# A change to a kernel

A Trainium2 kernel in raw Bass. Each change is traced through the code before it is run; then its result is given, and at the end why.

## The inputs

From the reference program:

~~~python
D_MODEL = 1024
BATCH = 1
SEQ = 512
DEPTH = 1
DEC_BATCH = 8
DEC_SEQ = 1
PAST_LEN = 4096
PAGE_SIZE = 128
MIX_WIDTH = D_MODEL
POOL_WIDTH = MIX_WIDTH // 2
POOL_GROUPS = 4
POOL_GROUP_DIM = POOL_WIDTH // POOL_GROUPS
POOL_WINDOWS = (2, 4, 8, 16)
POOL_BUF = max(POOL_WINDOWS) - 1
MLSTM_WIDTH = MIX_WIDTH - POOL_WIDTH
MLSTM_HEADS = 4
MLSTM_HEAD_DIM = MLSTM_WIDTH // MLSTM_HEADS
MLSTM_CHUNK = 64
N_MEM = 256
CA_HEADS = 4
CA_HEAD_DIM = D_MODEL // CA_HEADS
N_GROUPS = 4
EXPERTS_PER_GROUP = 4
N_EXPERTS = N_GROUPS * EXPERTS_PER_GROUP
TOP_K = 2
D_EXPERT = D_MODEL // 4
ALPHA = (2 * DEPTH) ** 0.25
BETA = (8 * DEPTH) ** -0.25
LN_EPS = 1e-5
GATE_OFF = POOL_WIDTH + 4 * MLSTM_WIDTH
IN_COLS = GATE_OFF + 2 * MLSTM_HEADS
kernel_name = "hymba_pool_mlstm_memxattn_hmoe_step"
F32 = jnp.float32
~~~

The reference program's inputs, by name, type and shape:

~~~text
x_prompt: float32 [1, 512, 1024]
x_sample: float32 [8, 1, 1024]
mem_prompt: float32 [1, 256, 1024]
cache_pool: float32 [1, 8, 15, 512]
state_mlstm_C: float32 [1, 8, 4, 128, 128]
state_mlstm_n: float32 [1, 8, 4, 128]
state_mlstm_m: float32 [1, 8, 4]
cache_mem_k: float32 [1, 8, 256, 4, 256]
cache_mem_v: float32 [1, 8, 256, 4, 256]
emb_ln_g: float32 [1024]
emb_ln_b: float32 [1024]
w_in: float32 [1, 1024, 2568]
b_i: float32 [1, 4]
b_f: float32 [1, 4]
pool_w: float32 [1, 4, 128, 128]
pool_scale: float32 [1, 512]
mlstm_norm_g: float32 [1, 512]
w_out: float32 [1, 1024, 1024]
ln1_g: float32 [1, 1024]
ln1_b: float32 [1, 1024]
ca_wq: float32 [1, 1024, 1024]
ca_wk: float32 [1, 1024, 1024]
ca_wv: float32 [1, 1024, 1024]
ca_wo: float32 [1, 1024, 1024]
ln2_g: float32 [1, 1024]
ln2_b: float32 [1, 1024]
w_gr: float32 [1, 1024, 4]
b_gr: float32 [1, 4]
w_er: float32 [1, 1024, 16]
b_er: float32 [1, 16]
w_gate: float32 [1, 16, 1024, 256]
w_up: float32 [1, 16, 1024, 256]
w_down: float32 [1, 16, 256, 1024]
ln3_g: float32 [1, 1024]
ln3_b: float32 [1, 1024]
~~~

## The kernel

This version passes the check below. Parts that the changes do not touch are left out, as marked.

~~~python
import numpy as np
import concourse.bass as bass
from concourse import mybir
from contextlib import ExitStack
F32 = mybir.dt.float32
BF16 = mybir.dt.bfloat16
U32 = mybir.dt.uint32
I32 = mybir.dt.int32
ALU = mybir.AluOpType
ACT = mybir.ActivationFunctionType
AX = mybir.AxisListType.X
D = 1024
NP_, NS = 512, 8
NTOK = NP_ + NS
NT = 5
TR = NTOK // NT
LAST = NP_ - (NT - 1) * TR
KC = D // 128
H, HD = 4, 128
PW = 512
NPOOL = 15
NM = 256
CE = 256
NE, NG, EG = 16, 4, 4
# ... lines 25 to 30 stand in the diff
LW = 3
ALPHA = 2.0 ** 0.25
LN_EPS = 1e-5
GRP = [(0, 3 * TR), (3 * TR, 2 * TR)]
COLS = 316
PADC = 16
# ... lines 37 to 49 left out
def layer_kernel(nc, a, o):
    (o_xp, o_xs, o_ppool, o_pC, o_pn, o_pm, o_pmk, o_pmv, o_spool, o_sC, o_sn, o_sm) = o
    ctx = ExitStack()
    with ctx:
        def sb(name, shape, dt=F32):
            return ctx.enter_context(nc.sbuf_tensor(name, shape, dt))
        def sem(name):
            return ctx.enter_context(nc.semaphore(name))
        def dram(name, shape, dt=F32):
            return nc.dram_tensor(name, shape, dt, kind="Internal").ap()
        qk_d = dram("qk_d", [NS, 1024])
        swc_d = dram("swc_d", [NS, H])
# ... lines 62 to 68 stand in the diff
        wring = sb("wring", [128, WR, KC, 512])
        con = sb("con", [128, COLS])
        gb = sb("gb", [128, 2, D])
        mkT = sb("mkT", [128, KC, NM])
        mv = sb("mv", [128, 2, D])
        poolw = sb("poolw", [128, 4, 128])
# ... lines 75 to 98 left out
        uw = PADC + NTOK
# ... lines 100 to 108 left out
        earlier = lambda b: BUF[:b].count(BUF[b])
# ... lines 110 to 113 left out
        tokz = view(15854, LW * NE * R // 128, "p (j e w) -> p j e w", e=NE, w=LW)
# ... lines 115 to 123 left out
        paT = view(10464, 4160, "p (h m c) -> p h m c", h=4, m=2)
        Er = view(14830, 1024, "p (s m) -> p s m", s=4)
        qb = xT.rearrange("p k c -> p (k c)")[:, 0:4 * D].rearrange("p (s d) -> p s d", d=D)
        paz = view(14830, 2048, "p (m r c) -> p m r c", m=2, r=32)
        ctxT = mixT
        dnr = view(0, 6144, "p (s f d) -> p s f d", s=3, f=2)
# ... lines 130 to 152 left out
        lists = smp[0:C, 1056:1056 + LW * NE].rearrange("p (e w) -> p e w", w=LW)
        list1 = smp[0:C, 1106:1106 + LW]
        gate3 = smp[0:C, 1110:1113]
# ... lines 156 to 160 left out
        act_full, act_free, dve_full, dve_free = sem("act_full"), sem("act_free"), sem("dve_full"), sem("dve_free")
# ... lines 162 to 166 left out
        blk_in = [sem(f"blk_in{i}") for i in range(WR)]
# ... lines 168 to 184 left out
        sq2_out, kq_done = sem("sq2_out"), sem("kq_done")
        qb_in = [sem(f"qb_in{i}") for i in range(4)]
# ... lines 187 to 193 left out
        xg_in = [sem(f"xg_in{i}") for i in range(3)]
        dn_in = [sem(f"dn_in{i}") for i in range(3)]
# ... lines 196 to 198 left out
        y_out = [sem(f"y_out{i}") for i in range(3)]
# ... lines 200 to 203 left out
        xa_ready, tok_ready, gate_set = sem("xa_ready"), sem("tok_ready"), sem("gate_set")
# ... lines 205 to 207 left out
        at, used = {}, {}
# ... lines 209 to 221 left out
        gate_w = a["w_gate"][0].rearrange("e (p k) f -> p e k f", p=128)
        up_w = a["w_up"][0].rearrange("e (p k) f -> p e k f", p=128)
        gu_ring = wring.rearrange("p s k c -> p s (k c)").rearrange("p s (g k f) -> p s g k f", g=2, k=KC)
        down_w = a["w_down"][0].rearrange("e (f p) d -> p e f d", p=128)
        one_expert = lambda w, e: w[:, bass.ds(e, 1)].rearrange("p one k f -> p (one k) f")
# ... lines 227 to 237 left out
        def _(pe):
            na, nd = [0], [0]
            def bank_a():
                k = na[0]
                na[0] += 1
                if k >= 3:
                    pe.wait_ge(act_free, k - 2)
                return RING_A[k % 3]
            def bank_d():
                k = nd[0]
                nd[0] += 1
                if k >= 3:
                    pe.wait_ge(dve_free, k - 2)
                return RING_D[k % 3]
# ... lines 252 to 352 left out
            def scores(h):
# ... lines 354 to 364 left out
                last.then_inc(dve_full, 1)
                bk = bank_d()
                nc.tensor.transpose(bk[0:LAST, 0:128], kT[:, h, 4 * TR:NP_], ident).then_inc(dve_full, 1)
                at["keys", h] = nd[0]
            def numerators(h):
                for j in range(NT):
# ... lines 371 to 377 left out
                    last.then_inc(act_full, 1)
                at["numerators", h] = na[0]
            def state(h):
                pe.wait_ge(dve_free, at["keys", h])
# ... lines 382 to 388 left out
                last.then_inc(dve_full, 1)
                at["state", h] = nd[0]
            def transpose_heads(h, bk=None):
# ... lines 392 to 396 left out
                last.then_inc(dve_full, 1)
                at.setdefault(("heads", h), nd[0])
            def transpose_last(i):
# ... lines 400 to 403 left out
                last.then_inc(dve_full, 1)
# ... lines 405 to 431 left out
            for g in range(4):
                pe.wait_ge(dif_done, g + 1)
                for c0, cn in GRP:
                    bk = bank_a()
                    mm(bk[:, 0:cn], poolw[:, g, :], uT[:, g, PADC + c0:PADC + c0 + cn], start=True, stop=True).then_inc(act_full, 1)
            at["pool"] = na[0]
            def rows_project(t, names, src):
                for name in names:
                    w = use_block(name)
                    bk = bank_d()
                    contract(bk[0:TR, :], lambda k: src[:, k, t * TR:t * TR + TR], lambda k: w[:, k, :]).then_inc(dve_full, 1)
                    used[BI[name]] = (dve_full, nd[0])
            WO = ("wo0", "wo1")
            pe.wait_ge(act_free, na[0])
            pe.wait_ge(dve_free, nd[0])
# ... lines 447 to 456 left out
            pe.wait_ge(dve_free, at["heads", 3])
            for name, bk in zip(WO, banks):
                w = wring[:, BI[name] % WR]
                mm(bk[0:TR, :], mixT[:, KC - 1, 0:TR], w[:, KC - 1, :], start=False, stop=True).then_inc(dve_full, 1)
# ... lines 461 to 463 left out
            bk = bank_d()
            for h in range(H):
                last = nc.tensor.transpose(bk[0:NS, h * 128:h * 128 + 128], cq[:, h, :], ident)
            last.then_inc(dve_full, 1)
# ... lines 468 to 470 left out
            bk = bank_d()
            for h in range(H):
                last = nc.tensor.transpose(bk[:, h * NS:h * NS + NS], vsn[:, h * 128:h * 128 + 128], ident[0:NS, 0:NS])
            last.then_inc(dve_full, 1)
            samples_mixed = nd[0]
            rows_project(3, WO, mixT)
            transpose_x(2, x1_ready)
            pe.wait_ge(dve_free, samples_mixed)
# ... lines 479 to 482 left out
            pe.wait_ge(act_free, na[0])
            project("wq0", range(4), groups=GRP[1:2])
            project("wq1", range(4), groups=GRP[1:2])
            pe.wait_ge(act_free, na[0])
            for q in range(2):
                bk = bank_a()
                for k in range(4):
                    last = nc.tensor.transpose(bk[0:NS, k * 128:k * 128 + 128], qcT[:, 4 * q + k, NP_:NTOK], ident)
                last.then_inc(act_full, 1)
            at["sample q"] = na[0]
            project("wq1", range(4), groups=GRP[0:1])
            pe.wait_ge(act_free, na[0])
            NQ = NT * 4
            def attend(n):
                t, h = divmod(n, 4)
                bk = bank_a()
                for k in range(2):
                    last = mm(bk[0:TR, 0:NM], qcT[:, 2 * h + k, t * TR:t * TR + TR], mkT[:, 2 * h + k, :], start=(k == 0), stop=(k == 1))
                last.then_inc(act_full, 1)
# ... lines 502 to 512 stand in the diff
                for m in range(2):
                    last = mm(bk[:, 0:cn], mv[:, m, h * CE + ec * 128:h * CE + ec * 128 + 128], paT[:, h, m, c0:c0 + cn], start=(m == 0), stop=(m == 1))
                last.then_inc(act_full, 1)
            for n in range(NQ):
                attend(n)
# ... lines 518 to 530 stand in the diff
            def transpose_sample_scores():
                pe.wait_ge(k_used, NS)
                bk = bank_d()
                for m in range(2):
                    last = nc.tensor.transpose(bk[0:32, m * 128:m * 128 + 128], sS[:, m, :], ident)
                last.then_inc(dve_full, 1)
                at["sample scores"] = nd[0]
            def transpose_sample_probs():
                pe.wait_ge(s_prob, 1)
                bk = bank_d()
                for m in range(2):
                    last = nc.tensor.transpose(bk[:, m * 32:m * 32 + 32], Es[:, m * 128:m * 128 + 128], ident[0:32, 0:32])
                last.then_inc(dve_full, 1)
                at["sample probs"] = nd[0]
            CTX = MBANK[0]
            def sample_context(samples):
                pe.wait_ge(dve_free, at["sample probs"])
# ... lines 548 to 555 left out
            def transpose_context():
                pe.wait_ge(ctx_copied, 1)
                bk = bank_a()
                for ec in range(2):
                    last = nc.tensor.transpose(bk[:, ec * 256:ec * 256 + 128], ctxs[:, ec * 128:ec * 128 + 128], ident)
                last.then_inc(act_full, 1)
                at["sample context"] = na[0]
            def router(t):
                bk = bank_a()
                contract(bk[0:20, 0:TR], lambda k: wr[:, k, :], lambda k: xT[:, k, t * TR:t * TR + TR]).then_inc(act_full, 1)
                at["router", t] = na[0]
            def router_rows(t):
                pe.wait_ge(act_free, at["router", t])
                bk = bank_d()
                nc.tensor.transpose(bk[0:TR, 0:20], lgT[:, t % 2, :], ident[0:20, 0:20]).then_inc(dve_full, 1)
                at["router rows", t] = nd[0]
            def count_choices(n):
                a0, a1 = ROUTED[n]
                pe.wait_ge(mask_ready, n + 1)
                bk = bank_d()
                for t in range(a0, a1 + (a1 == NT)):
                    for i in range(min(t + 1, NT)):
                        last = mm(bk[0:TR, t * NE:t * NE + NE], (trib if i == t else onesb)[:, :], Mb16[:, i, :],
                                  start=(i == 0), stop=(i == min(t, NT - 1)))
                last.then_inc(dve_full, 1)
# ... lines 581 to 608 left out
            pe.wait_ge(act_free, na[0])
# ... lines 610 to 613 left out
            pe.wait_ge(dve_free, nd[0])
            GU = [ps[2], ps[3], ps[6]]
            YB = [ps[4], ps[5]]
            def turn_rows(e, s, k):
# ... lines 618 to 620 left out
                pe.wait_ge(xg_in[s], k * 16 + 16)
# ... lines 622 to 626 left out
            def gate_up(e, s, k):
                pe.wait_ge(blk_in[s], k * 32 + (16 * (NB // WR) + 32))
# ... lines 629 to 634 left out
            def down(e, s, k, first=False):
                pe.wait_ge(dn_in[s], k * 16 + 16)
# ... lines 637 to 657 left out
            with pe.Fori(1, 4) as i:
# ... lines 659 to 667 left out
            with pe.If(over > 0):
                with pe.Fori(0, NE) as e:
                    pe.wait_ge(ov_w, e * 48 + 48)
                    for c in range(1, NCH):
# ... lines 672 to 679 left out
                        for f in range(4):
                            last = contract(GU[0][:, f * C:f * C + C], lambda kk: gu_ring[:, 0, f // 2, kk, f % 2 * 128:f % 2 * 128 + 128],
# ... lines 682 to 684 left out
                        for q in range(2):
                            for f in range(2):
                                last = mm(YB[q][:, :], hh[:, 0, f, :], dnr[:, 0, f, q * 512:q * 512 + 512], start=(f == 0), stop=(f == 1))
                        last.then_inc(ov_y, 1)
        @block.sync
        def _(sp):
            def block_load(i):
                if i >= WR:
                    sp.wait_ge(*used[i - WR])
                sp.dma_start(wring[:, i % WR], BLOCKS[i][1]).then_inc(blk_in[i % WR], 16)
            def kv_load(n):
                if n >= 3:
                    if n - 3 < NS:
                        sp.wait_ge(k_used, n - 2)
                    else:
# ... lines 700 to 709 stand in the diff
                sp.dma_start(wring[:, 0, 2 * q:2 * q + 2, :], BLOCKS[0][1][:, 2 * q:2 * q + 2, :]).then_inc(wk_in[q] if q < 3 else blk_in[0], 16)
            block_load(1)
            xp = a["x_prompt"][0]
            for t in range(NT):
                sp.dma_start(xn[0:rows_of(t), t, :], xp[t * TR:t * TR + rows_of(t), :]).then_inc(x_in, 16)
            sp.dma_start(xn[LAST:TR, NT - 1, :], a["x_sample"][:, 0, :]).then_inc(x_in, 16)
            sp.dma_start(gb[:, 0, :], a["emb_ln_g"].partition_broadcast(128)).then_inc(emb_in, 16)
            sp.dma_start(gb[:, 1, :], a["emb_ln_b"].partition_broadcast(128)).then_inc(emb_in, 16)
            block_load(2)
            sp.dma_start(cache, a["cache_pool"][0].rearrange("b r c -> (b r) c")).then_inc(cache_in, 16)
            for i in range(3, BI["wc0"] + 1):
                block_load(i)
            sp.wait_ge(act_full, at["pool"])
            for n in range(3):
                kv_load(n)
# ... lines 725 to 736 stand in the diff
            expert_load(0, 0)
            for n in range(NS + 3, 2 * NS):
                kv_load(n)
            sp.wait_ge(v_used, NS)
            for e in range(3):
                down_load(e, e)
            for e in (1, 2):
                sp.wait_ge(*used[NB - WR + e])
                expert_load(e, e)
            def refill(e, s):
                sp.wait_ge(gu_full, e - 2)
# ... lines 748 to 757 stand in the diff
                sp.wait_ge(gu_full, NE)
                sp.wait_ge(lst_out, 16 * 2 * NT)
                sp.wait_ge(y_full, NE)
                with sp.Fori(0, NE) as e:
                    sp.wait_ge(ov_go, e * (NCH - 1) + 1)
                    sp.dma_start(gu_ring[:, 0, 0], one_expert(gate_w, e)).then_inc(ov_w, 16)
                    sp.dma_start(gu_ring[:, 0, 1], one_expert(up_w, e)).then_inc(ov_w, 16)
                    sp.dma_start(dnr[:, 0], one_expert(down_w, e)).then_inc(ov_w, 16)
                    for c in range(1, NCH):
# ... lines 767 to 770 left out
                        sp.dma_start(list1.bitcast(U32).unsqueeze(1), lst_e[c * C:c * C + C, bass.ds(e, 1), :]).then_inc(ov_idx, 16)
                sp.wait_ge(ov_go, NE * (NCH - 1) + 1)
            for s in range(3):
                sp.wait_ge(y_out[s], 16 * (6 if s == 0 else 5))
            for t in range(NT):
                sp.dma_start(xn[0:TR, t, :], acc_d[t * TR:t * TR + TR, :]).then_inc(x3_in[t], 16)
# ... lines 777 to 791 left out
        def _(act):
            nf = [0]
            steps = [0]
            A = nc.scalar.activation
            def full():
                k = nf[0]
                nf[0] += 1
                act.wait_ge(act_full, k + 1)
                return RING_A[k % 3]
# ... lines 801 to 805 left out
            for m in range(2):
                for q in range(2):
                    bk = full()
                    A(memT[:, 4 * q:4 * q + 4, m * 128:m * 128 + 128], bk[:, :].rearrange("p (k c) -> p k c", k=4), ACT.Copy).then_inc(act_free, 1)
            for name, dstn in (("k", mkn), ("v", mv)):
                for hf in range(2):
                    for m in range(2):
                        bk = full()
                        A(dstn[:, m, hf * 512:hf * 512 + 512], bk[:, :], ACT.Copy).then_inc(act_free, 1)
                        act.wait_ge(act_free, nf[0])
                        out = (o_pmk if name == "k" else o_pmv)[0, 0].rearrange("(m p) h e -> p m (h e)", p=128)
                        act.dma_start(out[:, m, hf * 512:hf * 512 + 512], dstn[:, m, hf * 512:hf * 512 + 512]).then_inc(mk_out if name == "k" else mv_out, 16)
            for m in range(2):
                for q in range(2):
                    bk = full()
                    A(mkT[:, 4 * q:4 * q + 4, m * 128:m * 128 + 128], bk[:, :].rearrange("p (k c) -> p k c", k=4), ACT.Copy).then_inc(act_free, 1)
            def take_x(t):
                for q in range(2):
                    bk = full()
                    A(xT[:, 4 * q:4 * q + 4, t * TR:t * TR + TR], bk[:, 0:4 * TR].rearrange("p (k c) -> p k c", k=4), ACT.Copy).then_inc(act_free, 1)
# ... lines 826 to 829 left out
            for c0, cn in GRP:
                bk = full()
                A(irow[:, c0:c0 + cn], bk[0:4, 0:cn], ACT.Identity, bias=colv[0:4, 8:9])
                A(frow[:, c0:c0 + cn], bk[32:36, 0:cn], ACT.Identity, bias=colv[32:36, 9:10]).then_inc(act_free, 1)
            act.wait_ge(act_free, nf[0])
            link(A(trow, frow, ACT.Abs))
            link(A(trow, trow, ACT.Exp, scale=-1.0))
            A(trow, trow, ACT.Ln, bias=1.0).then_inc(rows_act, 1)
            def take_projection(dstn, cts, scale, groups=GRP, off=0):
                for ct in cts:
                    for c0, cn in groups:
                        bk = full()
                        A(dstn[:, ct, off + c0:off + c0 + cn], bk[:, 0:cn], ACT.Copy, scale=scale).then_inc(act_free, 1)
            take_projection(qT, range(4), HD ** -0.5)
            act.wait_ge(rows_dve, 1)
            A(trow[:, 0:NP_], trow[:, 0:NP_], ACT.Exp, scale=-1.0).then_inc(rows_act, 1)
# ... lines 846 to 849 left out
            def weights(h):
                act.wait_ge(mb_full, h + 1)
                mb = MBANK[h % 2]
                act.wait_ge(dve_free, at["gcol"])
# ... lines 854 to 859 left out
            def take_numerators(h):
                if h >= 2:
                    act.wait_ge(dve_full, at["heads", h - 2])
                for j in range(NT):
                    bk = full()
                    r = rows_of(j)
                    A(hn[0:r, h % 2, j, :], bk[0:r, 0:HD + 1], ACT.Copy).then_inc(act_free, 1)
            def take_og(cts):
                for ct in cts:
                    for c0, cn in GRP:
                        bk = full()
                        A(sgT[:, ct, c0:c0 + cn], bk[:, 0:cn], ACT.Exp, scale=-1.0).then_inc(act_free, 1)
            def finish_og(cts):
                act.wait_ge(act_free, nf[0])
                x = sgT[:, cts[0]:cts[1] + 1, :]
                link(A(x, x, ACT.Ln, bias=1.0))
                A(x, x, ACT.Exp, scale=-1.0).then_inc(sig_done, 1)
            weights(0)
            act.wait_ge(sgate_dif, 1)
            A(sg8[:, 12:20], sg8[:, 12:20], ACT.Exp)
            A(sg8[:, 20:24], sg8[:, 8:12], ACT.Exp, scale=-1.0).then_inc(sgate_exp, 1)
# ... lines 881 to 894 left out
            for g in range(4):
                for c0, cn in GRP:
                    bk = full()
                    A(mixT[:, g, c0:c0 + cn], bk[:, 0:cn], ACT.Copy, scale=colv[:, g:g + 1]).then_inc(act_free, 1)
# ... lines 899 to 907 left out
            for q in range(2):
                bk = full()
                A(qs2[:, q * 512:q * 512 + 512], bk[0:NS, :], ACT.Copy).then_inc(act_free, 1)
            take_queries(1, GRP[0:1])
            def take_context(h, ec, group, samples):
                c0, cn = group
# ... lines 914 to 923 stand in the diff
                A(Er[0:TR, s, :], Er[0:TR, s, :], ACT.Copy, scale=mx4[0:TR, 8 + s:9 + s]).then_inc(prob_ready, 1)
            NQ = NT * 4
            act.wait_ge(c_store[1], 16 * BUF.count(1))
            for n in range(NQ):
                bk = full()
                act.wait_ge(nmax_done, n + 1)
# ... lines 930 to 943 stand in the diff
            A(Es, RING_D[(at["sample scores"] - 1) % 3][0:32, 0:NM], ACT.Exp, bias=mx4[0:32, 0:1], accum_out=mx4[0:32, 4:5]).then_inc(s_exp, 1)
            def take_router(t):
                bk = full()
                if t >= 2:
                    act.wait_ge(dve_full, at["router rows", t - 2])
                A(lgT[:, t % 2, :], bk[0:20, 0:TR], ACT.Identity, bias=colv[0:20, 10:11]).then_inc(act_free, 1)
            def route_exp(n):
                r = rt[:, ROUTED[n][0]:ROUTED[n][1], :]
                for i, x in enumerate((r[:, :, 20:24], r[:, :, 93:94])):
                    act.wait_ge(rt_dve, 2 * n + i + 1)
                    A(x, x, ACT.Exp).then_inc(rt_act, 1)
            def take_sample_context():
                bk = full()
                assert nf[0] == at["sample context"]
                for ec in range(2):
                    src = bk[:, ec * 256:ec * 256 + 132].rearrange("p (h r) -> p h r", h=4)[:, :, 0:32:4]
                    last = A(ctxT.rearrange("p (h e) c -> p h e c", e=2)[:, :, ec, NP_:NTOK], src, ACT.Copy)
                last.then_inc(act_free, 1)
            def turn_x(t):
                act.wait_ge(x2_ready, t + 1)
                A(xturn[0:TR, t], xn[0:TR, t, :].rearrange("p (q k) -> p k q", k=KC), ACT.Copy).then_inc(x2_turned, 1)
                act.wait_ge(x2_turned, t + 1)
                act.dma_start(x2_d[t * TR:t * TR + TR, :], xturn[0:TR, t].rearrange("p k q -> p (k q)")).then_inc(x2_out, 16)
            act.wait_ge(kq_done, NS)
            for t in range(NT):
# ... lines 969 to 971 left out
                if t == NT - 3:
                    act.wait_ge(v_used, NS)
                    act.wait_ge(sn_out, 16)
                    A(ctxs, MBANK[0][:, 0:CE], ACT.Copy).then_inc(ctx_copied, 1)
# ... lines 976 to 978 left out
                elif t == NT - 1:
# ... lines 980 to 989 left out
            def expert_in(e, s):
                act.wait_ge(xgT_full, e * 2 + 1)
                A(xgT[:, s, 0:4, :], ps[0][:, :].rearrange("p (k c) -> p k c", k=4), ACT.Copy).then_inc(xgT_act, 1)
            def expert_exp(e, s):
# ... lines 994 to 996 left out
                A(sgm[:, 0, :], GU[s][:, 0:2 * C], ACT.Exp, scale=-1.0).then_inc(sgm_ready, 1)
            def expert_out(e, s, k):
                act.wait_ge(y_full, e + 1)
                if not (isinstance(k, int) and k == 0):
                    act.wait_ge(y_out[s], k * 16)
                act.wait_ge(gate_set, e + 1)
                A(ysb[:, s, 0:512], ps[4][:, :], ACT.Copy, scale=gate3[:, s:s + 1]).then_inc(y_act, 1)
# ... lines 1004 to 1006 left out
            for t in range(NT):
                A(xn[0:TR, t, :], xn[0:TR, t, :], ACT.Copy, scale=ALPHA).then_inc(xa_ready, 1)
                act.wait_ge(xa_ready, t + 1)
                act.dma_start(acc_d[t * TR:t * TR + TR, :], xn[0:TR, t, :]).then_inc(acc_out, 16)
# ... lines 1011 to 1029 left out
            with act.If(over > 0):
                act.wait_ge(y_out[0], 96)
                with act.Fori(0, NE * (NCH - 1)) as n:
                    act.wait_ge(ov_gu, n + 1)
                    A(sgm[:, 0, :], GU[0][:, 0:2 * C], ACT.Exp, scale=-1.0).then_inc(ov_sg, 1)
            for t in range(NT):
                act.wait_ge(x3_var, t + 1)
                r = rstd[0:TR, t:t + 1]
                A(r, agg3[0:TR, t, 1:2], ACT.Sqrt, bias=eps[0:TR, :]).then_inc(x3_root, 1)
                if t < NT - 1:
                    act.wait_ge(x3_rstd, t + 1)
                    act.wait_ge(x3_centred, t + 1)
                    A(xn[0:TR, t, :], xn[0:TR, t, :], ACT.Copy, scale=r).then_inc(x3_scaled, 1)
        @block.vector
        def _(dve):
            V = nc.vector
            nf = [0]
            steps = [0]
            def full():
                k = nf[0]
                nf[0] += 1
                dve.wait_ge(dve_full, k + 1)
                return RING_D[k % 3]
# ... lines 1053 to 1083 left out
            last.then_inc(dve_free, 1)
# ... lines 1085 to 1157 left out
            def take_state(h):
# ... lines 1159 to 1162 left out
                V.tensor_copy(Cout[0:1, h % 2, HD:2 * HD], bk[0:1, HD:2 * HD]).then_inc(dve_free, 1)
# ... lines 1164 to 1186 left out
            def take_heads(h):
                bk = full()
                dve.wait_ge(sig_done, h // 2 + 1)
                V.scalar_tensor_tensor(mixT[:, 4 + h, 0:NP_], bk[:, :], colv[:, 4 + h:5 + h], sgT[:, h, 0:NP_], ALU.mult, ALU.mult).then_inc(dve_free, 1)
# ... lines 1191 to 1196 left out
            def take_last(i):
                bk = full()
                V.tensor_copy(un[0:NPOOL + NS, 256 * i:256 * i + 256], bk[0:NPOOL + NS, 0:256]).then_inc(dve_free, 1)
# ... lines 1200 to 1246 left out
            def take_logits(t):
                bk = full()
                V.tensor_copy(rt[:, t, 0:20], bk[0:TR, 0:20]).then_inc(dve_free, 1)
            def residual(t, signal, between=()):
                for q in range(2):
# ... lines 1252 to 1254 left out
                    bk = full()
                    x = xn[0:TR, t, q * 512:q * 512 + 512]
                    V.scalar_tensor_tensor(x, x, ALPHA, bk[0:TR, :], ALU.mult, ALU.add).then_inc(dve_free, 1)
                    dve.wait_ge(dve_free, nf[0])
# ... lines 1259 to 1265 left out
            bk = full()
            ck = P[0:NS, 10964:10964 + 512]
            link(V.tensor_tensor(v4(ck), v4(bk[0:NS, :]), b4(sg8[:, 16:20]), ALU.mult))
            V.tensor_tensor(vsn, vsn, ck, ALU.add).then_inc(dve_free, 1)
            dve.wait_ge(dve_free, nf[0])
# ... lines 1271 to 1284 left out
            bk = full()
            for h in range(H):
                last = V.scalar_tensor_tensor(mixT[:, 4 + h, NP_:NTOK], bk[:, h * NS:h * NS + NS], colv[:, 4 + h:5 + h], sgT[:, h, NP_:NTOK], ALU.mult, ALU.mult)
            last.then_inc(dve_free, 1)
            residual(3, x1_ready)
            residual(4, x1_ready)
            NQ = NT * 4
            def finish_probs(n):
                dve.wait_ge(act_free, at["attend", n])
                s = n % 4
                V.reciprocal(mx4[0:TR, 8 + s:9 + s], mx4[0:TR, 4 + s:5 + s]).then_inc(inv_done, 1)
# ... lines 1296 to 1313 stand in the diff
                V.tensor_reduce(mx4[0:32, 0:1], bk[0:32, 0:NM], AX, ALU.max, negate=True).then_inc(s_nmax, 1)
                dve.wait_ge(s_exp, 1)
                V.reciprocal(mx4[0:32, 8:9], mx4[0:32, 4:5]).then_inc(dve_free, 1)
                dve.wait_ge(dve_free, nf[0])
                V.tensor_scalar(Es, Es, mx4[0:32, 8:9], None, ALU.mult).then_inc(s_prob, 1)
            def take_sample_probs():
                bk = full()
# ... lines 1321 to 1324 left out
                last.then_inc(dve_free, 1)
# ... lines 1326 to 1330 left out
            def choose(n):
# ... lines 1332 to 1334 left out
                O1, O2, tmp = [r[:, :, lo:lo + 16].rearrange("p t (g j) -> p t g j", g=NG) for lo in (40, 56, 72)]
                sc4 = lambda x: x.broadcast_to([TR, T, 4])
                by_group = lambda x: x.unsqueeze(3).broadcast_to([TR, T, NG, EG])
                by_expert = lambda x: x.unsqueeze(2).broadcast_to([TR, T, NG, EG])
# ... lines 1339 to 1347 left out
                link(V.tensor_tensor(tmp, e16.rearrange("p t (g j) -> p t g j", g=NG), by_group(og), ALU.mult))
# ... lines 1349 to 1370 left out
            def list_rows(n):
# ... lines 1372 to 1374 left out
                base = con[0:TR, 296:312].unsqueeze(1).broadcast_to([TR, T, NE])
# ... lines 1376 to 1379 left out
                last.then_inc(dve_free, 1)
                dve.wait_ge(dve_free, nf[0])
# ... lines 1382 to 1386 left out
            def choose_now(n):
                dve.wait_ge(dve_free, nf[0])
# ... lines 1389 to 1423 left out
            def expert_out(e, s, k):
                dve.wait_ge(y_full, e + 1)
                if not (isinstance(k, int) and k == 0):
                    dve.wait_ge(y_out[s], k * 16)
                dve.wait_ge(gate_set, e + 1)
                V.tensor_scalar(ysb[:, s, 512:D], ps[5][:, :], gate3[:, s:s + 1], None, ALU.mult).then_inc(y_dve, 1)
# ... lines 1430 to 1450 left out
            with dve.If(over > 0):
                dve.wait_ge(y_out[0], 96)
                with dve.Fori(0, NE * (NCH - 1)) as n:
# ... lines 1454 to 1467 left out
                    V.tensor_scalar(ysb[:, 0, 512:D], ps[5][:, :], list1[:, 1:2], None, ALU.mult).then_inc(ov_yc, 1)
# ... lines 1469 to 1484 left out
        def _(pool):
            G = nc.gpsimd
# ... lines 1487 to 1491 left out
            link(G.memset(half[:, :], -0.5))
            G.memset(eps[:, :], LN_EPS)
            G.memset(onesb[:, :], 1.0)
            link(G.memset(wg[:, :, :], 0.0))
# ... lines 1496 to 1506 left out
            def norm_rstd():
# ... lines 1508 to 1510 left out
                link(G.tensor_scalar(x, agg[0:TR, 1:2], LN_EPS, None, ALU.add))
                G.tensor_tensor(x, x, half[0:TR, 0:1], ALU.pow).then_inc(rstd_ready, 1)
# ... lines 1513 to 1520 left out
            for t in range(1, NT):
                norm_rstd()
            G.memset(uT[:, :, 0:PADC], 0.0)
            G.memset(pp[:, :, 0:PADC], 0.0)
            G.memset(hn[:, :, :, :], 1.0)
# ... lines 1526 to 1532 stand in the diff
                offs = [0]
                for t in range(NT):
                    offs.append(offs[-1] + NP_ - t * TR)
                for t in range(NT):
                    pool.wait_ge(dve_free, at["scores", h, t])
                    r = rows_of(t)
                    blk = pst[0:r, offs[t]:offs[t] + r]
                    G.affine_select(blk, blk, pattern=[[1, r]], compare_op=ALU.is_ge, fill=0.0, base=0, channel_multiplier=-1).then_inc(sel_done, 1)
            def head_rstd(h, n, m):
                pool.wait_ge(hs_var, h + 1)
                link(G.tensor_scalar(den[0:n, 1, 0:m], hagg[0:n, 0:m, 1:2].rearrange("p t c -> p (t c)"), LN_EPS, None, ALU.add))
                G.tensor_tensor(den[0:n, 1, 0:m], den[0:n, 1, 0:m], half[0:n, 0:m], ALU.pow).then_inc(hs_rstd, 1)
            def state_out(h):
                pool.wait_ge(dve_free, at["state", h])
                pool.dma_start(o_pC[0, 0, h], Cout[:, h % 2, 0:HD]).then_inc(c_out[h % 2], 16)
                pool.dma_start(o_pn[0, 0, h:h + 1], Cout[0:1, h % 2, HD:2 * HD]).then_inc(c_out[h % 2], 16)
            def load_state(b):
# ... lines 1550 to 1553 left out
                pool.dma_start(qk_b[i], qk_d[b].partition_broadcast(128)).then_inc(c_in[i], 16)
            def update_state(b):
# ... lines 1556 to 1559 left out
                G.tensor_tensor(c, c, wv, ALU.mult)
                link(G.tensor_tensor(k, k, vv, ALU.mult))
                G.tensor_tensor(c, c, k, ALU.add).then_inc(cupd_done, 1)
                pool.wait_ge(cupd_done, b + 1)
                pool.dma_start(o_sC[0, b].rearrange("h v k -> v h k"), c).then_inc(c_store[BUF[b]], 16)
            def window_sums(g):
# ... lines 1566 to 1568 left out
                add_windows(G.tensor_tensor, g, link).then_inc(usum_done, 1)
# ... lines 1570 to 1579 left out
            pool.dma_start(wcb[:, :, :].rearrange("p b h -> p (b h)"), swc_d.rearrange("b h -> (b h)").partition_broadcast(128)).then_inc(bounce, 16)
# ... lines 1581 to 1603 left out
            def norm_vectors(gname, bname):
                pool.dma_start(gb[:, 0, :], a[gname][0].partition_broadcast(128)).then_inc(gb_in, 16)
                pool.dma_start(gb[:, 1, :], a[bname][0].partition_broadcast(128)).then_inc(gb_in, 16)
# ... lines 1607 to 1610 left out
            pool.wait_ge(dve_free, at["last u", 1])
# ... lines 1612 to 1622 left out
            pool.dma_start(o_xp[0, 0:(NT - 1) * TR, :], a["ln3_b"][0].partition_broadcast((NT - 1) * TR)).then_inc(beta_out, 16)
            pool.wait_ge(act_free, at["sample q"])
            pool.dma_start(sq2_d, qs2).then_inc(sq2_out, 16)
            for b in range(NS):
                pool.wait_ge(kv_in[b % 3], 16 * (b // 3 + 1))
                pool.wait_ge(qb_in[b % 4], 16 * (b // 4 + 1))
# ... lines 1629 to 1635 stand in the diff
            pool.wait_ge(tok_ready, 2)
            def scatter_lists(n):
                pool.wait_ge(dst_ready, n + 1)
                for t in range(*ROUTED[n]):
                    for k in range(2):
                        pool.indirect_dma_start(out=lst_d, out_offset=bass.IndirectOffsetOnAxis(ap=dst[:, k, t:t + 1], axis=0),
                                                in_=tokg[:, t, k, :].bitcast(U32), in_offset=None).then_inc(lst_out, 16)
# ... lines 1643 to 1648 left out
            pool.wait_ge(lst_out, 16 * 2 * NT)
            pool.dma_start(lists.bitcast(U32), lst_e[0:C, :, :]).then_inc(idx_in, 16)
            pool.wait_ge(idx_in, 16)
            pool.wait_ge(x2_out, 16 * NT)
            def gather(e):
                s = e % 3
# ... lines 1655 to 1674 stand in the diff
                set_gate(e)
            norm_vectors("ln3_g", "ln3_b")
            for e in range(3, NE + 2):
                if e < NE:
                    gather(e)
# ... lines 1680 to 1682 left out
                if 3 <= e - 2 < NE:
                    set_gate(e - 2)
            for e in range(NE - 3, NE):
# ... lines 1686 to 1688 left out
            with pool.If(over > 0):
                pool.wait_ge(xgT_full, 2 * NE)
                pool.wait_ge(y_out[(NE - 1) % 3], 16 * ((NE - 1) // 3 + 1))
                def step(i, done):
                    G.tensor_tensor(turn[:, i:i + 1], turn[:, 3:4], turn[:, 3:4], ALU.mult).then_inc(done, 1)
# ... lines 1694 to 1696 left out
                with pool.Fori(0, NE * (NCH - 1)) as n:
                    pool.wait_ge(ov_idx, n * 16 + 16)
                    step(0, ov_turn)
                    pool.indirect_dma_start(out=xg[:, 0, :], out_offset=None, in_=x2_d,
                                            in_offset=bass.IndirectOffsetOnAxis(ap=list1[:, 0:1].bitcast(U32), axis=0)).then_inc(ov_x, 16)
                    pool.wait_ge(ov_yc, n + 1)
                    step(1, ov_back)
                    pool.indirect_dma_start(out=acc_d, out_offset=bass.IndirectOffsetOnAxis(ap=list1[:, 2:3].bitcast(U32), axis=0),
                                            in_=ysb[:, 0, :], in_offset=None, compute_op=ALU.add).then_inc(ov_out, 16)
# ... lines 1706 to 1726 left out
~~~

## The check

Each version is built for the chip and then run in the instruction-level simulator with its race detector on. The run must end, and the outputs must be finite and agree with the reference within bounds. A version can fail by a data race, a semaphore race, a deadlock, NaN or inf, wrong values, a read of memory that it has not written, or a refusal by the build. The simulator fills memory that was never written with NaN and refuses most reads of bytes that still belong to an earlier tile.

## Change 1, to the kernel above

~~~diff
--- before.py
+++ after.py
@@ -25,6 +25,7 @@
 DE = 256
 C = 128
 NCH = -(-NTOK // C)
+ORDER = [j % NG * EG + j // NG for j in range(NE)]
 R = NCH * C
 WR = 3
 ROUTED = [(0, 2), (2, 3), (3, 4), (4, NT)]
@@ -62,7 +63,7 @@
         sq2_d = dram("sq2_d", [NS, D])
         x2_d = dram("x2_d", [NTOK, D])
         lst_d = dram("lst_d", [NE * R, LW], U32)
-        acc_d = dram("acc_d", [NTOK + R, D])
+        acc_d = dram("acc_d", [NTOK + NG * R, D])
         lst_e = lst_d.rearrange("(r e) w -> r e w", e=NE)
         xn = sb("xn", [128, NT, D])
         xT = sb("xT", [128, KC, NTOK])
@@ -502,11 +503,11 @@
                 at["attend", n] = na[0]
             def transpose_probs(n):
                 pe.wait_ge(prob_ready, n + 1)
-                bk = bank_a()
+                bk = bank_d()
                 for m in range(2):
                     last = nc.tensor.transpose(bk[:, m * TR:m * TR + TR], Er[0:TR, n % 4, m * 128:m * 128 + 128], ident[0:TR, 0:TR])
-                last.then_inc(act_full, 1)
-                at["probs", n] = na[0]
+                last.then_inc(dve_full, 1)
+                at["probs", n] = nd[0]
             def context(h, ec, group):
                 c0, cn = group
                 bk = bank_a()
@@ -518,13 +519,13 @@
                 if n >= 3:
                     transpose_probs(n - 3)
                 if n >= 16:
-                    pe.wait_ge(act_free, at["probs", 11])
+                    pe.wait_ge(dve_free, at["probs", 11])
                     for g in (2 * (n - 16), 2 * (n - 16) + 1):
                         context(g // 2, g % 2, GRP[0])
             contexts_early = na[0]
             for n in range(NQ - 3, NQ):
                 transpose_probs(n)
-            pe.wait_ge(act_free, at["probs", NQ - 1])
+            pe.wait_ge(dve_free, at["probs", NQ - 1])
             for g in range(8):
                 context(g // 2, g % 2, GRP[1])
             contexts_late = na[0]
@@ -700,10 +701,10 @@
                         sp.wait_ge(v_used, n - 3 - NS + 1)
                 sp.dma_start(kvr[:, n % 3], kv_src[n].rearrange("(m p) h e -> p m (h e)", p=128)).then_inc(kv_in[n % 3], 16)
             def expert_load(e, s):
-                sp.dma_start(gu_ring[:, s, 0], one_expert(gate_w, e)).then_inc(blk_in[s], 16)
-                sp.dma_start(gu_ring[:, s, 1], one_expert(up_w, e)).then_inc(blk_in[s], 16)
+                sp.dma_start(gu_ring[:, s, 0], one_expert(gate_w, ORDER[e])).then_inc(blk_in[s], 16)
+                sp.dma_start(gu_ring[:, s, 1], one_expert(up_w, ORDER[e])).then_inc(blk_in[s], 16)
             def down_load(e, s):
-                sp.dma_start(dnr[:, s], one_expert(down_w, e)).then_inc(dn_in[s], 16)
+                sp.dma_start(dnr[:, s], one_expert(down_w, ORDER[e])).then_inc(dn_in[s], 16)
             for m in range(2):
                 sp.dma_start(memn[:, m, :], a["mem_prompt"][0, m * 128:m * 128 + 128, :]).then_inc(mem_in[m], 16)
             for q in range(4):
@@ -725,12 +726,14 @@
             block_load(BI["wc1"])
             sp.wait_ge(*used[BI["wq1"]])
             sp.wait_ge(sq2_out, 16)
-            for b in range(NS):
-                if b >= 4:
-                    sp.wait_ge(kq_done, b - 3)
+            for b in range(4):
                 sp.dma_start(qb[:, b % 4], sq2_d[b].partition_broadcast(128)).then_inc(qb_in[b % 4], 16)
-                if b >= 2:
-                    kv_load(b + 1)
+            for b in range(4, NS):
+                sp.wait_ge(kq_done, b - 3)
+                sp.dma_start(qb[:, b % 4], sq2_d[b].partition_broadcast(128)).then_inc(qb_in[b % 4], 16)
+                kv_load(b - 1)
+            kv_load(NS - 1)
+            kv_load(NS)
             kv_load(NS + 1)
             kv_load(NS + 2)
             sp.wait_ge(*used[NB - WR])
@@ -748,10 +751,8 @@
                 expert_load(e, s)
                 sp.wait_ge(y_full, e - 2)
                 down_load(e, s)
-            with sp.Fori(0, 4) as i:
-                for u in range(3):
-                    refill(i * 3 + (3 + u), u)
-            refill(NE - 1, (NE - 1) % 3)
+            for e in range(3, NE):
+                refill(e, e % 3)
             sp.wait_ge(flag_ready, 1)
             over = sp.value_load(flag[0:1, 0:1], min_val=0, max_val=1)
             with sp.If(over > 0):
@@ -914,10 +915,6 @@
                 bk = full()
                 cn -= samples
                 A(ctxT[:, 2 * h + ec, c0:c0 + cn], bk[:, 0:cn], ACT.Copy).then_inc(act_free, 1)
-            def take_probs(n):
-                t, h = divmod(n, 4)
-                bk = full()
-                A(paT[:, h, :, t * TR:t * TR + TR], bk[:, 0:2 * TR].rearrange("p (m c) -> p m c", m=2), ACT.Copy).then_inc(act_free, 1)
             def scale_probs(n):
                 act.wait_ge(inv_done, n + 1)
                 s = n % 4
@@ -930,14 +927,10 @@
                 A(Er[0:TR, n % 4, :], bk[0:TR, 0:NM], ACT.Exp, bias=mx4[0:TR, n % 4:n % 4 + 1], accum_out=mx4[0:TR, 4 + n % 4:5 + n % 4]).then_inc(act_free, 1)
                 if n >= 1:
                     scale_probs(n - 1)
-                if n >= 3:
-                    take_probs(n - 3)
                 if n >= 16:
                     for g in (2 * (n - 16), 2 * (n - 16) + 1):
                         take_context(g // 2, g % 2, GRP[0], 0)
             scale_probs(NQ - 1)
-            for n in range(NQ - 3, NQ):
-                take_probs(n)
             for g in range(8):
                 take_context(g // 2, g % 2, GRP[1], NS)
             act.wait_ge(s_nmax, 1)
@@ -1296,18 +1289,27 @@
             def sample_scores(b):
                 dve.wait_ge(kq_done, b + 1)
                 V.tensor_reduce(sS[:, :, 4 * b:4 * b + 4], kvr[:, b % 3].rearrange("p m (h e) -> p m h e", h=4), AX, ALU.add).then_inc(k_used, 1)
-            later = (8, 10, 12, 14, 16, 18)
+            def take_probs(n):
+                t, h = divmod(n, 4)
+                bk = full()
+                assert nf[0] == at["probs", n]
+                V.tensor_copy(paT[:, h, :, t * TR:t * TR + TR], bk[:, 0:2 * TR].rearrange("p (m c) -> p m c", m=2)).then_inc(dve_free, 1)
+            later = (8, 11, 14, 16, 18)
             for n in range(NQ):
                 k = at["attend", n] - 1
                 dve.wait_ge(act_full, k + 1)
                 V.tensor_reduce(mx4[0:TR, n % 4:n % 4 + 1], RING_A[k % 3][0:TR, 0:NM], AX, ALU.max, negate=True).then_inc(nmax_done, 1)
                 if n >= 1:
                     finish_probs(n - 1)
+                if n >= 3:
+                    take_probs(n - 3)
                 if n in later:
                     sample_scores(later.index(n))
             finish_probs(NQ - 1)
-            sample_scores(NS - 2)
-            sample_scores(NS - 1)
+            for n in range(NQ - 3, NQ):
+                take_probs(n)
+            for b in range(len(later), NS):
+                sample_scores(b)
             def sample_softmax():
                 bk = full()
                 assert nf[0] == at["sample scores"]
@@ -1526,7 +1528,7 @@
             G.memset(gcol[:, :], 1.0)
             G.memset(vn[:, :, :, HD:HD + 1], 1.0)
             G.memset(tokz[:, :, :, 0:2], 0.0)
-            G.iota(tokz[:, :, :, 2].bitcast(I32), pattern=[[1, R // 128], [0, NE]], base=NTOK, channel_multiplier=R // 128).then_inc(memset_done, 1)
+            G.iota(tokz[:, :, :, 2].bitcast(I32), pattern=[[1, R // 128], [R, NG], [0, EG]], base=NTOK, channel_multiplier=R // 128).then_inc(memset_done, 1)
             pool.wait_ge(memset_done, 1)
             pool.dma_start(lst_d.rearrange("(p r) w -> p (r w)", p=128), tokz.bitcast(U32).rearrange("p j e w -> p (j e w)")).then_inc(lst_zero, 16)
             def masks(h):
@@ -1629,7 +1631,7 @@
                 x = kvr[:, b % 3]
                 G.tensor_tensor(x, x, qb[:, b % 4:b % 4 + 1].broadcast_to([128, 2, D]), ALU.mult).then_inc(kq_done, 1)
             pool.wait_ge(sq2_out, 16)
-            pool.wait_ge(act_free, at["probs", 4 * NT - 1])
+            pool.wait_ge(dve_free, at["probs", 4 * NT - 1])
             G.memset(paz, 0.0).then_inc(paz_zero, 1)
             for w in (0, 2):
                 G.iota(tokg[:, :, :, w].bitcast(I32), pattern=[[TR, NT], [0, 2]], base=0, channel_multiplier=1).then_inc(tok_ready, 1)
@@ -1655,20 +1657,20 @@
                 if e >= 3:
                     pool.wait_ge(xgT_full, 2 * (e - 2))
                 pool.indirect_dma_start(out=xg[:, s, :], out_offset=None, in_=x2_d,
-                                        in_offset=bass.IndirectOffsetOnAxis(ap=lists[:, e, 0:1].bitcast(U32), axis=0)).then_inc(xg_in[s], 16)
+                                        in_offset=bass.IndirectOffsetOnAxis(ap=lists[:, ORDER[e], 0:1].bitcast(U32), axis=0)).then_inc(xg_in[s], 16)
             def set_gate(e):
                 if e >= 3:
                     pool.wait_ge(y_act, e - 2)
                     pool.wait_ge(y_dve, e - 2)
-                G.tensor_copy(gate3[:, e % 3:e % 3 + 1], lists[:, e, 1:2]).then_inc(gate_set, 1)
+                G.tensor_copy(gate3[:, e % 3:e % 3 + 1], lists[:, ORDER[e], 1:2]).then_inc(gate_set, 1)
             def scatter(e):
                 pool.wait_ge(y_act, e + 1)
                 pool.wait_ge(y_dve, e + 1)
                 if e == 0:
                     pool.wait_ge(acc_out, 16 * NT)
-                else:
-                    pool.wait_ge(y_out[(e - 1) % 3], 16 * ((e - 1) // 3 + 1))
-                pool.indirect_dma_start(out=acc_d, out_offset=bass.IndirectOffsetOnAxis(ap=lists[:, e, 2:3].bitcast(U32), axis=0),
+                elif e >= NG:
+                    pool.wait_ge(y_out[(e - NG) % 3], 16 * ((e - NG) // 3 + 1))
+                pool.indirect_dma_start(out=acc_d, out_offset=bass.IndirectOffsetOnAxis(ap=lists[:, ORDER[e], 2:3].bitcast(U32), axis=0),
                                         in_=ysb[:, e % 3, :], in_offset=None, compute_op=ALU.add).then_inc(y_out[e % 3], 16)
             for e in range(3):
                 gather(e)
~~~

### Trace

1. Hunks in order.
 - `ORDER` is new: expert visiting order.
 - `acc_d`: 520+640 rows become 520+4·640 = 3080.
 - PE `transpose_probs`: RING_A/`act_full` becomes RING_D/`dve_full`. The two `context` waits move to `dve_free`.
 - SP expert and down loads are indexed by `ORDER[e]`.
 - SP `qb`/`kv_load` order changes, and the refill loop is unrolled.
 - Act loses `take_probs`; DVE gains it, with an assert. `later` shrinks to five entries.
 - Pool: iota pattern, `paz` wait, `lists` indices, `scatter` wait.

2. ORDER: j=0..4 gives 0,4,8,12,1; j=13,14,15 gives 7,11,15. It is a permutation, and position j belongs to group j%4. Users are gate, up and down loads, gather row, gate and scatter row, all with Python integers: the refill loop is now `range(3, NE)`, the Pool loops are Python. The old loop covered 3..14 plus 15, so the new one has the same trips. The overflow path keeps natural order for weights and for `lst_e`. Consistent.

3. Iota: tokz is [128,5,16,3], and partition p, column j is list row r=5p+j. The value is 520+5p+j+640·(e//4), maximum 520+639+1920 = 3079, inside 3080. Element count 5·4·4 = 80 = 5·16, and the inner order (group, expert in group) matches e. Is a three-entry pattern legal on a two-free-dim output? Counts agree; the printed lines show no rule against it, and the Trainium skill does not say. A small residual risk.

4. Scatter: the old wait was on e-1, the new one on e-4. Can two accumulates in flight touch one row? The DMA page of the Trainium skill warns that an accumulate beside another access of the same bytes loses writes. Positions e, e-1, e-2, e-3 have four different groups. `choose` multiplies the expert scores by `by_group(og)`, so both choices of a token lie in its chosen group; token rows are disjoint. Padding rows lie in separate 640-row regions per group, unique within an expert. Same-group neighbours are e and e-4, which are ordered.

5. Can `y_out[(e-4)%3]` be met by the wrong increments, since e-1 uses the same semaphore? Take e=4: the wait is y_out[0]≥16, with scatters 0 and 3 on it. Scatter 3 is issued after `y_act`≥4, and Act's `expert_out(3)` waited y_out[0]≥16 first. So 16 was there before scatter 3 started. e=15: y_out[2]≥64; positions 2,5,8,11 give 64, and 14 was issued only after that value. Each semaphore has one DMA in flight. No mixed count.

6. Does the detector object to overlapping indirect writes of `acc_d`? `scatter_lists` already issues several indirect writes to `lst_d` with no wait among them, so whole-tensor treatment of plain ones is unlikely. Final readers: SP waits y_out 96, 80, 80, all 16 scatters.

7. Overflow path: Pool waits only y_out[0]≥96. Scatters 13 and 14 were implied done before by the chain of waits on e-1; that chain is gone. Their groups are 1 and 2; the overflow starts at expert 0, group 0. It needs `over > 0`, an expert with more than 128 of 520·2 choices (mean 65). The flag's value is not printed.

8. Unwritten padding rows: scatter adds onto `acc_d` rows ≥520. The printed writers cover only the 520 token rows, and the printed readers take only those. The enlarged region is of the same kind as the old one; whether left-out lines zero it is not shown.

9. DVE `take_probs` order. PE's D ring has probs 0..19 and, later, sample scores; DVE calls `full()` in the same order, checked by `nf[0] == at["probs", n]` and the existing assert. Ring A sequence is attend n plus, from 16, two contexts; Act takes exp then two contexts. They match.

10. Deadlock in the loop. PE at n=3: attend 3 needs exp 0; transposing probs 0 needs prob_ready 1, from Act at n=1, needing inv_done 1, from DVE at n=1. DVE at n=3 then takes probs 0. At n=10, transposing probs 7 needs its bank freed by take 4 (DVE n=7). At n=16 PE waits take 11, done at DVE n=14. Tail: transposes 17,18,19 need takes 14,15,16, done at n=17,18,19. No cycle.

11. Er reuse. Exp n overwrites Er[n%4], read by the transpose of n-4. Act's removed `full()` in `take_probs(n-4)` used to order this. Is it still ordered? PE does transpose(n-4) at trip n-1, before attend(n), and Act's exp waits act_full for attend(n). The Trainium skill's TensorE page states MATMULs complete in program order; a transpose is one. n=4: transpose 0 at trip 3, attend 4 after. Ordered.

12. paT first write by DVE. Act's guard `act.wait_ge(c_store[1], ...)` is not on DVE. Chain: that wait, exp 0, scale 0, prob_ready, PE transpose, dve_full, DVE copy. DVE's own `ck` at 10964 lies in paT, and its use is followed by `dve.wait_ge(dve_free, nf[0])`. The guard reaches the new writer.

13. paT read by PE: contexts for columns 0..311 need tiles 0..2, n 0..11, waited through `dve_free`; the rest waits for probs 19. Pool's `paz` memset over Er waits take 19, hence transpose 19, hence all earlier Act work up to scale 19, early contexts included.

14. PSUM operand: `bk[:, 0:208]` fp32 is 832 bytes of one bank, copied by VectorE to SBUF; a legal single PSUM input.

15. SP order: qb 0..3; then b=4: kq_done≥1, qb 4, kv_load(3) with k_used≥1; b=7: kq_done≥4, kv_load(6) with k_used≥4; then 7,8,9,10 with k_used≥5,6,7,8. All are issued once. kq_done≥4 needs kv 3, already issued at b=4. DVE b=3 at n=16 needs kq_done 4: kv 3 after k_used 1 (n=8). b=4 at n=18 needs kv 4 after k_used 2 (n=11). After the loop b=5..7 follow in turn; `range(5, 8)` completes eight. qb slot reuse is held by kq_done≥b-3.

16. mx4: negated maximum n overwrites a column read by exp n-4; DVE at trip n-1 waited act_free for attend n-2. Reciprocal n follows exp n, which follows scale n-4 on Act. Both intact.

17. Weighing: no certain fault. The riskiest new access is overlapping accumulates on `acc_d`, closed by group-disjoint rows and the padding pattern `[R, NG]`; next is Er reuse, closed by PE order. Left over are the iota pattern form and detector strictness. The forecast is a pass.

Verdict before the run: it passes the check (chance of passing: 82 in 100).

### Result

The version passed the check. It also gave the right result on a Trainium2 chip.

## Why change 1 passed

A near version failed with a data race:

~~~text
RaceCondition: Single-core race (core 0)
READ(acc_d) without proper synchronization with prior op WRITE(acc_d) that updates y_out0 to 16, but this READ only waited on y_out0 >= 0. Both are SDMA packets (numbered per (queue, engine) ring, over the whole run, in the order their producers registered them): prior is packet #87 on SWDGE queue 0 (qPoolDynamic) engine 6; current is packet #89 on SWDGE queue 0 (qPoolDynamic) engine 6: same ring (engine 6), but no packet from #87 up to (not including) #89 carries DMB, and a bit on the later packet itself orders nothing before it. Remedy: DMB on the earlier packet (or one between them) if the  [cut]
[cut]
~~~

From that version to this one:

~~~diff
--- before.py
+++ after.py
@@ -64,5 +64,5 @@
         x2_d = dram("x2_d", [NTOK, D])
         lst_d = dram("lst_d", [NE * R, LW], U32)
-        acc_d = dram("acc_d", [NTOK + R, D])
+        acc_d = dram("acc_d", [NTOK + NG * R, D])
         lst_e = lst_d.rearrange("(r e) w -> r e w", e=NE)
         xn = sb("xn", [128, NT, D])
@@ -1529,5 +1529,5 @@
             G.memset(vn[:, :, :, HD:HD + 1], 1.0)
             G.memset(tokz[:, :, :, 0:2], 0.0)
-            G.iota(tokz[:, :, :, 2].bitcast(I32), pattern=[[1, R // 128], [0, NE]], base=NTOK, channel_multiplier=R // 128).then_inc(memset_done, 1)
+            G.iota(tokz[:, :, :, 2].bitcast(I32), pattern=[[1, R // 128], [R, NG], [0, EG]], base=NTOK, channel_multiplier=R // 128).then_inc(memset_done, 1)
             pool.wait_ge(memset_done, 1)
             pool.dma_start(lst_d.rearrange("(p r) w -> p (r w)", p=128), tokz.bitcast(U32).rearrange("p j e w -> p (j e w)")).then_inc(lst_zero, 16)
~~~

The most fragile place is `elif e >= NG:` in `scatter`, which no longer orders the accumulates of successive positions into `acc_d`: by this wait alone four could be in flight together, and by the waits for the three `ysb` slots (step 5) three can. The DMA skill page says that an accumulate reads its destination and writes it later, and that another access of the same bytes must wait for the earlier DMA's semaphore. The rows must therefore be disjoint.

Token rows are kept apart by `ORDER`: positions e-3 to e belong to four groups, and `by_group(og)` points to one group per token. Padding rows are kept apart by `[R, NG], [0, EG]`: list row r of group g names 520 + 640g + r, up to 3079, inside the 3080 rows of `acc_d`. Positions e-4 and e share a group and are ordered by the `y_out` wait.

The near version has `[0, NE]` and `NTOK + R` rows, so padding at list row r of every expert names row 520 + r. Its message reports a READ of `acc_d` against the WRITE that takes `y_out0` to 16, which is position 0's scatter, while the READ waited on `y_out0 >= 0`. The reader is likely position 1's scatter, meeting position 0 in a shared padding row. The differing lines touch only padding destinations and the size, so the token rows were not the cause.

The trace in hindsight. The forecast was right. Step 4 decided it, with steps 3 and 5: disjoint token rows, a 640-row padding region per group, and one DMA in flight per `y_out` semaphore. The result settles the three-entry iota pattern of step 3 and the strictness doubt of step 6, which was a guess. Step 4 rests partly on left-out lines of `choose`, and step 5 on the left-out calls that pass `k`. Whether `over` was 1, as step 7's overflow path needs, is not printed (not run, as far as shown).

To carry over. When a change lets several accumulating indirect DMAs into one DRAM tensor be in flight together, check that all their destination rows are disjoint, the dummy rows named by padding entries included, and that the tensor is large enough for them.
